# A change to a kernel

A Trainium2 kernel in raw Bass. Each change is traced through the code before it is run; then its result is given, and at the end why.

## The inputs

From the reference program:

~~~python
D_MODEL = 1024
BATCH = 1
SEQ = 512
DEPTH = 1
HEAD_DIM = 64
N_RWKV_HEADS = 8
RWKV_WIDTH = N_RWKV_HEADS * HEAD_DIM
DECAY_LORA = 64
AAA_LORA = 64
GATE_LORA = 128
GN_EPS = 64e-5
N_Q_HEADS = 8
N_KV_HEADS = 2
Q_PER_KV = N_Q_HEADS // N_KV_HEADS
ATTN_WIDTH = N_Q_HEADS * HEAD_DIM
KV_WIDTH = N_KV_HEADS * HEAD_DIM
WINDOW = 128
BLOCK = 128
RWKV_COLS = 3 * RWKV_WIDTH + DECAY_LORA + AAA_LORA + GATE_LORA
ATTN_COLS = ATTN_WIDTH + 2 * KV_WIDTH
IN_COLS = RWKV_COLS + ATTN_COLS
MIX_WIDTH = RWKV_WIDTH + ATTN_WIDTH
D_FF = 2816
NORM_EPS = 1e-5
_first_inputs = first_inputs
_narrow_inputs = first_inputs
CHUNK = 64
D_RNN = 1280
RNN_HEADS = 20
RNN_HEAD_DIM = D_RNN // RNN_HEADS
CONV_WIDTH = 4
LRU_C = 8.0
D_SGU = 1024
SGU_GROUPS = 8
SGU_GROUP_DIM = D_SGU // SGU_GROUPS
SGU_BLOCK = 128
N_BRANCH = 2
D_FF_2 = 4 * D_MODEL
D_IN = 2 * D_RNN + 2 * D_SGU + N_BRANCH * D_MODEL
EPS = 1e-6
_first_inputs_2 = second_inputs
_narrow_inputs_2 = second_inputs
DEPTH_3 = 2
def setup_inputs(seed=0):
    out = dict(first_inputs(seed))
    for name, value in second_inputs(seed + 1).items():
        if name != "x":
            out[name + "_2"] = value
    for name, value in third_inputs(seed + 2).items():
        if name != "x":
            out[name + "_3"] = value
    return out
def setup_inputs(seed=0):
    import zlib
    import numpy as np
    out = dict(_drawn_inputs(seed))
    spreads = {}
    factors = {}
    for name, (base, spread) in spreads.items():
        noise = np.random.default_rng([zlib.crc32(name.encode()), seed]).standard_normal(out[name].shape)
        drawn = base * np.exp(spread * noise) if base else spread * noise
        out[name] = jnp.asarray(drawn.astype(out[name].dtype))
    for name, factor in factors.items():
        out[name] = (out[name] * factor).astype(out[name].dtype)
    return out
~~~

## The kernel

This version passes the check below. Parts that the changes do not touch are left out, as marked.

~~~python
from contextlib import ExitStack
import numpy as np
# ... lines 3 to 8 stand in the diff
P = 128
# ... lines 10 to 17 stand in the diff
HEAD = 64
RW_HEADS = 8
PAIRS = RW_HEADS // 2
LC = 64
NLC = T // LC
# ... lines 23 to 29 left out
RNNC = 1280 // P
# ... lines 31 to 34 left out
S5_N = T // S5_L
SSD_H, SSD_REP = 16, 8
CH = 128
# ... lines 38 to 61 stand in the diff
    ("norm_ffn1", 8), ("norm_mix", 8), ("b_in_attn", 6), ("shift_mix", 14), ("w0", 4), ("a0", 4),
    ("k_k", 4), ("k_a", 4), ("r_k", 4), ("ln_w", 4), ("ln_b", 4), ("norm_ffn2", 8), ("norm_final", 8),
    ("norm_mix_g", 8), ("conv_w", 40), ("conv_b", 10), ("lru_b_a", 10), ("lru_b_x", 10), ("lru_lambda", 10),
# ... lines 65 to 73 left out
N_VEC = _n
# ... lines 75 to 86 left out
def block1_consts():
    i = np.arange(P)
    m = pair_masks()
    parts = [("head_ones", ((i[:, None] // HEAD) == (i[None, :] // HEAD)).astype(np.float32)),
# ... lines 91 to 105 left out
def block2_consts():
    chunk = np.arange(P) // 64
# ... lines 108 to 114 left out
def block3_consts():
# ... lines 116 to 120 left out
    last = np.zeros((P, P), np.float32)
# ... lines 122 to 125 left out
def block4_consts():
# ... lines 127 to 134 left out
    parts = [("rotate", rot)]
# ... lines 136 to 141 left out
    for h in range(RET_H):
        parts.append((f"q_decay{h}", np.tile(np.exp(lg[h] * (i + 1.0)), (P, 1)).astype(f)))
    parts.append(("k_decay", np.exp(lg[None, :] * (CH - 1.0 - i)[:, None]).astype(f)))
    parts.append(("chunk_decay", np.tile(np.exp(lg * CH)[None, :], (P, 1)).astype(f)))
    return parts
CONSTS = {1: block1_consts, 2: block2_consts, 3: block3_consts, 4: block4_consts}
def const_columns(which):
    at, out = 0, {}
# ... lines 150 to 153 left out
class Steps:
    def __init__(self, eng, sem):
        self.eng, self.sem, self.base, self.n, self.i, self.per = eng, sem, 0, 0, None, 0
    def loop(self, i, per):
        self.base, self.i, self.per, self.n = self.base + self.n, i, per, 0
# ... lines 159 to 163 left out
    def then(self, ins):
        ins.then_inc(self.sem, 1)
        self.n += 1
        self.eng.wait_ge(self.sem, self.value())
class Core:
    def __init__(self, nc, ctx, dram, which):
# ... lines 170 to 189 stand in the diff
        self.norm = {n: self.sem(f"norm_{n}") for n in ("squared", "summed", "var", "inv", "rstd", "consts")}
        self.const_loads = 0
        self.norms = 0
        self.block_sems = []
    def sem(self, name):
        s = self.nc.alloc_semaphore(name)
        self.block_sems.append(s)
        return s
# ... lines 198 to 203 left out
    def const(self, which, name, part=slice(None)):
        at, n = const_columns(which)[0][name]
        return self.cst[part, at:at + n]
    def const_load(self, eng, which, signal):
        n = const_columns(which)[1]
        eng.dma_start(self.cst[:, 0:n], self.dram[f"consts{which}"]).then_inc(signal, 16)
    def width_of(self, s):
        for g in self.gemms.values():
            if g.first <= s < g.first + g.n:
                return g.width
        raise ValueError(s)
    def one_load(self, sp, s, r, width, wait):
        if wait is not None:
            sp.wait_ge(self.products_done, wait)
        sp.dma_start(self.weight_ring[:, r, 0:width], self.dram["weights"][s, :, 0:width])\
            .then_inc(self.slot_loaded[r], 16)
# ... lines 220 to 222 left out
    def stream(self, sp, g):
        lo, hi = g.first + RING, g.first + g.n
        rounds = max(0, hi - lo) // RING
        if rounds > 0:
            with sp.Fori(0, rounds) as i:
                for j in range(RING):
# ... lines 229 to 262 stand in the diff
        if rounds > 1:
            with pe.Fori(0, rounds - 1) as i:
                round_of(i, body, body)
# ... lines 266 to 275 stand in the diff
                eng.wait_ge(self.products_done, g.first + (b + 1) * g.q)
                set_ = l % sets
                read(b, [self.acc[:, set_ * mb + m, :] for m in range(mb)], set_)
        rounds = g.blocks // per
        if rounds > 0:
            with eng.Fori(0, rounds) as i:
# ... lines 282 to 284 left out
def start_stage(core, block0):
    nc = core.nc
    loaded, eye_zero = core.sem("inputs_loaded"), core.sem("eye_zeroed")
    with nc.Block(no_gpsimd_drain=True) as block:
        @block.sync
        def _(sp):
            sp.dma_start(core.x[:, :, :], core.dram["x"]).then_inc(loaded, 16)
            sp.dma_start(core.vec[:, :], core.dram["vectors"]).then_inc(loaded, 16)
            core.first_loads(sp)
            core.const_load(sp, block0, loaded)
            sp.wait_ge(loaded, 48)
        @block.gpsimd
        def _(pool):
            nc.gpsimd.memset(core.ones[:, :], 1.0)
            nc.gpsimd.memset(core.eye[:, :], 0.0).then_inc(eye_zero, 1)
# ... lines 300 to 306 stand in the diff
    nth = core.norms
    core.norms += 1
    dst = core.h if dst is None else dst
    with nc.Block(no_gpsimd_drain=True) as block:
        @block.sync
        def _(sp):
            if load_consts:
                core.const_load(sp, load_consts, consts_in)
                core.const_loads += 16
                sp.wait_ge(consts_in, core.const_loads)
        @block.scalar
        def _(act):
            for c in range(DC):
                nc.scalar.activation(core.p[:, c, :], core.x[:, c, :], ACT.Square).then_inc(squared, 1)
            act.wait_ge(inv_ready, nth + 1)
            nc.scalar.activation(core.rstd[:, :], core.rstd[:, :], ACT.Sqrt).then_inc(rstd_ready, 1)
        @block.tensor
        def _(pe):
            for c in range(DC):
                pe.wait_ge(squared, DC * nth + c + 1)
                mm = pe.matmul(core.acc[:, 0, :], core.ones[:, :], core.p[:, c, :], start=(c == 0), stop=(c == DC - 1))
            mm.then_inc(summed, 1)
        @block.vector
        def _(dve):
            dve.wait_ge(summed, nth + 1)
            nc.vector.tensor_scalar(core.rstd[:, :], core.acc[:, 0, :], 1.0 / D, eps, ALU.mult, ALU.add).then_inc(var_ready, 1)
            dve.wait_ge(var_ready, nth + 1)
            nc.vector.reciprocal(core.rstd[:, :], core.rstd[:, :]).then_inc(inv_ready, 1)
            dve.wait_ge(rstd_ready, nth + 1)
            for c in range(DC):
                nc.vector.scalar_tensor_tensor(out=dst[:, c, :], in0=core.x[:, c, :], scalar=core.vcol(gain[0], gain[1] + c),
# ... lines 338 to 401 stand in the diff
        "shift_step", "lora_act", "lora_mm", "lora_read", "lora_loaded", "zeroed"))
    lora = p[:, 20:23, :]
# ... lines 404 to 407 left out
        def _(sp):
            sp.dma_start(lora, core.dram["lora"]).then_inc(lora_loaded, 16)
        @block.gpsimd
        def _(pool):
            nc.gpsimd.memset(bd_zero, 0.0).then_inc(zeroed, 1)
            pool.wait_ge(zeroed, 1)
# ... lines 414 to 451 left out
    nc, p, scr, h, acc = core.nc, core.p, core.scr, core.h, core.acc
# ... lines 453 to 459 left out
    et, gt, ft, at = two(33), two(35), two(37), two(39)
# ... lines 461 to 466 left out
    chunks = lambda a: a.rearrange("p (c t) -> p c t", t=LC)
    small = core.small
# ... lines 469 to 475 left out
    eye = core.eye[:, :]
# ... lines 477 to 654 left out
def attention_stage(core):
    nc, p, scr, h, acc, small = core.nc, core.p, core.scr, core.h, core.acc, core.small
# ... lines 657 to 668 left out
    with nc.Block(no_gpsimd_drain=True) as block:
        sinks_in = core.sem("at_sinks")
        @block.sync
        def _(sp):
            sp.dma_start(sinks, core.dram["sinks"].partition_broadcast(P)).then_inc(sinks_in, 16)
            sp.wait_ge(sinks_in, 16)
        @block.gpsimd
        def _(pool):
            nc.gpsimd.memset(kdup[:, :, 0:AB], 0.0)
            nc.gpsimd.memset(vtok[:, 0, :], 0.0)
            nc.gpsimd.memset(qz, 0.0).then_inc(q["biased"], 1)
# ... lines 680 to 723 left out
        def _(act):
            with act.Fori(0, NAB) as n:
                act.wait_ge(q["max"], n + 1)
                for hd in range(Q_HEADS):
                    nc.scalar.activation(sc[:, hd, :], sc[:, hd, :], ACT.Exp, bias=nmx[:, hd:hd + 1], accum_out=rs[:, hd:hd + 1])
                nc.scalar.activation(es, es, ACT.Exp).then_inc(q["exp"], 1)
        @block.tensor
        def _(pe):
# ... lines 732 to 738 left out
            with pe.Fori(0, NAB) as n:
# ... lines 740 to 758 left out
                for c in range(4):
                    ins = pe.transpose(acc[:, 1, c * AB:(c + 1) * AB], otok[:, c * AB:(c + 1) * AB], core.eye[:, :])
                ins.then_inc(q["ot"], 1)
BAND0 = const_columns(1)[0]["band0"][0]
# ... lines 763 to 778 stand in the diff
    mine.then(v.tensor_scalar(e, x, 0.0, None, ALU.min))
    ins = v.tensor_tensor(e, e, m, ALU.subtract)
# ... lines 781 to 798 left out
def rnn_stage(core):
    nc, p, scr, h, acc, small = core.nc, core.p, core.scr, core.h, core.acc, core.small
    names = ("step", "sp_dve", "sp_act", "weights", "conv", "gates", "r", "i", "exped", "decay", "half", "root", "gelu")
    q = {s: core.sem(f"rnn_{s}") for s in names}
# ... lines 803 to 812 left out
        def _(sp):
            sp.dma_start(core.cst[:, 128:128 + 2 * RNNC * P], core.dram["lru_w"]).then_inc(q["weights"], 16)
            sp.wait_ge(q["weights"], 16)
# ... lines 816 to 895 left out
def sgu_stage(core):
    nc, p, scr, h, acc = core.nc, core.p, core.scr, core.h, core.acc
# ... lines 898 to 904 left out
    blocks = lambda a: a.rearrange("p (n t) -> p n t", t=P)
    with nc.Block(no_gpsimd_drain=True) as block:
        @block.sync
        def _(sp):
            sp.dma_start(wt, core.dram["sgu_w"]).then_inc(q["loaded"], 16)
            sp.dma_start(scr[:, 0:2, :].rearrange("p a t -> p (a t)"), core.dram["sgu_b"].partition_broadcast(P)).then_inc(q["loaded"], 16)
        @block.gpsimd
        def _(pool):
            pool.wait_ge(q["loaded"], 32)
            nc.gpsimd.tensor_tensor(wt, wt, core.const(2, "sgu_mask").unsqueeze(1).to_broadcast([P, SGU_G, P]), ALU.mult).then_inc(q["masked"], 1)
# ... lines 915 to 937 left out
        def _(act):
# ... lines 939 to 947 left out
            for g in range(SGU_G):
                act.wait_ge(q["turned"], g + 1)
                s.activation(vt[:, :, g * P:(g + 1) * P], blocks(acc[:, g % 4, :]), ACT.Copy).then_inc(q["turned_read"], 1)
        @block.tensor
        def _(pe):
# ... lines 953 to 967 left out
            for g in range(SGU_G):
                pe.wait_ge(q["turned_read"], g + 1)
                if g >= 4:
                    pe.wait_ge(q["mixed_read"], g - 3)
# ... lines 972 to 978 stand in the diff
    with nc.Block(no_gpsimd_drain=True) as block:
# ... lines 980 to 990 stand in the diff
                    c = b * mb + m
                    if first:
                        ins = nc.vector.tensor_tensor(p[:, 36 + c, :], banks[m], p[:, gate + c, :], ALU.mult)
                    else:
                        t = scr[:, s * mb + m, :]
                        ins = nc.vector.tensor_tensor(t, banks[m], p[:, gate + c, :], ALU.mult)
                ins.then_inc(core.acc_free, 1)
                if not first:
                    dve.wait_ge(core.acc_free, core.blocks_read + b + 1)
                    for m in range(mb):
# ... lines 1001 to 1053 stand in the diff
        def _(sp):
# ... lines 1055 to 1067 stand in the diff
            def read(b, banks, s):
# ... lines 1069 to 1078 stand in the diff
    q = {s: core.sem(f"sd_{s}") for s in names}
    R = slice(0, SSD_H)
# ... lines 1081 to 1090 left out
        def _(pool):
            nc.gpsimd.memset(scr[:, 1, :], 0.0)
            nc.gpsimd.memset(scr[:, 3, :], 0.0).then_inc(q["zeroed"], 1)
# ... lines 1094 to 1150 left out
    nc, p, scr, h, acc, small = core.nc, core.p, core.scr, core.h, core.acc, core.small
# ... lines 1152 to 1235 left out
        def _(act):
            with act.Fori(0, NCH) as n:
                for b in range(4):
                    act.wait_ge(q["seg"], 4 * n + b + 1)
                    nc.scalar.activation(mt[:, 4 * b:4 * b + 4, :], mt[:, 4 * b:4 * b + 4, :], ACT.Exp).then_inc(q["exp"], 1)
# ... lines 1241 to 1274 left out
    nc, p, scr, h, acc = core.nc, core.p, core.scr, core.h, core.acc
# ... lines 1276 to 1290 left out
        def _(pe):
            for c in range(8):
                pe.wait_ge(q["sq"], c + 1)
                ins = pe.matmul(acc[:, c // 4, :], core.ones[:, :], h[:, c, :], start=(c % 4 == 0), stop=(c % 4 == 3))
            ins.then_inc(q["sum"], 1)
# ... lines 1296 to 1318 left out
    nc, p, scr, cst = core.nc, core.p, core.scr, core.cst
# ... lines 1320 to 1346 left out
        def _(pool):
            for c in range(DC):
                nc.gpsimd.tensor_copy(spread[:, c, :].rearrange("p (l n) -> p l n", l=S5_L),
                                      p[:, S5U + c, :].rearrange("p (n l) -> p l n", l=S5_L)).then_inc(q["lifted"], 1)
# ... lines 1351 to 1421 left out
def s5_state_stage(core):
    nc, p, scr, h, acc, cst = core.nc, core.p, core.scr, core.h, core.acc, core.cst
# ... lines 1424 to 1429 left out
    NB = 8
    rows = lambda a: a.rearrange("p a (g s i) -> p (a g) s i", g=4, i=S5_IN)
    cols = lambda a: a.rearrange("p a (g c) -> p (a g) c", g=4)
# ... lines 1433 to 1467 left out
        def _(act):
            with act.Fori(0, S5_G // NB) as c:
                act.wait_ge(q["rt"], c + 1)
                nc.scalar.activation(cols(rt), acc[:, 0:2, :].rearrange("p a (g c) -> p (a g) c", g=4), ACT.Copy).then_inc(q["rt_read"], 1)
# ... lines 1472 to 1487 left out
def s5_output_stage(core):
    nc, p, scr, h, acc, cst = core.nc, core.p, core.scr, core.h, core.acc, core.cst
# ... lines 1490 to 1493 left out
    NB = 8
# ... lines 1495 to 1506 left out
    last = core.small[:, 0:NB * S5_IN].rearrange("p (g o) -> p g o", o=S5_IN)
    lift = core.dram["lift"].rearrange("(g o) (l n) -> l o g n", o=S5_IN, l=S5_L)
    with nc.Block(no_gpsimd_drain=True) as block:
# ... lines 1510 to 1522 left out
        def _(pool):
            nc.gpsimd.memset(cpad, 0.0)
            nc.gpsimd.memset(bpad, 0.0).then_inc(q["zeroed"], 1)
# ... lines 1526 to 1548 left out
        def _(act):
            def rounds(i, first):
# ... lines 1551 to 1576 left out
def s5_skip_stage(core):
    nc, p = core.nc, core.p
    step = core.sem("s5_skipped")
    with nc.Block(no_gpsimd_drain=True) as block:
        @block.vector
        def _(dve):
            for c in range(DC):
                by_token = lambda a: a.rearrange("p (n l) -> p n l", l=S5_L)
                u = by_token(p[:, S5U + c, :])
                nc.vector.scalar_tensor_tensor(out=u, in0=u, scalar=core.vcol("s5_d", c), in1=p[:, 36 + c, :].rearrange("p (l n) -> p n l", l=S5_L),
                                               op0=ALU.mult, op1=ALU.add).then_inc(step, 1)
        @block.scalar
        def _(act):
            nc.scalar.activation(p[:, Z:Z + DC, :], p[:, Z:Z + DC, :], ACT.Silu)
            for c in range(DC):
                act.wait_ge(step, c + 1)
# ... lines 1593 to 1616 stand in the diff
                nc.vector.tensor_tensor(t, t, p[:, bass.ds(S5U + b * mb, mb), :], ALU.mult).then_inc(step, 1)
# ... lines 1618 to 1624 stand in the diff
    ssd_prepare_stage(core)
    ssd_stage(core)
    ssd_gate_stage(core)
    s5_discretize_stage(core)
    s5_state_stage(core)
# ... lines 1630 to 1636 stand in the diff
    nc, p, scr, acc = core.nc, core.p, core.scr, core.acc
    names = ("rot", "sin", "cos", "turned")
    q = {s: core.sem(f"rr_{s}") for s in names}
    table = lambda name, c: core.const(4, f"{name}{c % 2}")
    with nc.Block(no_gpsimd_drain=True) as block:
        @block.tensor
        def _(pe):
            for c in range(2 * DC):
                if c >= BANKS:
                    pe.wait_ge(q["sin"], c - BANKS + 1)
                pe.matmul(acc[:, c % BANKS, :], core.const(4, "rotate"), p[:, RQ + c, :], start=True, stop=True).then_inc(q["rot"], 1)
        @block.gpsimd
        def _(pool):
            for c in range(2 * DC):
                pool.wait_ge(q["rot"], c + 1)
                nc.gpsimd.tensor_tensor(p[:, RQ + c, :], p[:, RQ + c, :], table("cos", c), ALU.mult).then_inc(q["cos"], 1)
        @block.vector
        def _(dve):
            for c in range(2 * DC):
# ... lines 1656 to 1659 left out
                nc.vector.tensor_tensor(t, acc[:, c % BANKS, :], table("sin", c), ALU.mult).then_inc(q["sin"], 1)
# ... lines 1661 to 1663 left out
def retention_stage(core):
    nc, p, scr, h, acc, small = core.nc, core.p, core.scr, core.h, core.acc, core.small
# ... lines 1666 to 1675 left out
    with nc.Block(no_gpsimd_drain=True) as block:
        @block.gpsimd
        def _(pool):
            def chunk(n, first=False, last=False):
# ... lines 1680 to 1689 left out
        def _(act):
            s = nc.scalar
            def chunk(n, first=False, last=False):
# ... lines 1693 to 1762 left out
        def _(pe):
            mm = pe.matmul
            def chunk(n, first=False, last=False):
# ... lines 1766 to 1780 left out
                for pair in range(0, RET_H, 2):
                    for hd in (pair, pair + 1):
                        for j in range(0 if first else 2):
                            mm(acc[:, 4 + hd, :], q_now[:, 2 * hd + j, :], state(hd)[:, j, :], start=(j == 0), stop=False)
                        mm(acc[:, 4 + hd, :], s_t[:, hd, :], value(hd, n), start=first, stop=True).then_inc(q["o"], 1)
# ... lines 1786 to 1798 left out
            chunk(0, first=True)
            with pe.Fori(1, NCH - 1) as n:
                chunk(n)
            chunk(NCH - 1, last=True)
# ... lines 1803 to 1813 stand in the diff
    def fill(name, *mats):
        g = gemms.get(name)
        if g is None:
            return
        cols = g.cols // len(mats)
        for b in range(g.blocks):
            for sub in range(g.q):
                slot = out[g.first + b * g.q + sub, :, 0:g.width].reshape(P, g.kc, g.cols)
                for j, w in enumerate(mats):
                    part = w[sub * g.kc * P:(sub + 1) * g.kc * P, b * cols:(b + 1) * cols]
# ... lines 1824 to 1845 left out
def lay_vectors(inputs):
# ... lines 1847 to 1855 left out
    cols = [a[src[name]].reshape(k, P) for name, k in VECTORS]
# ... lines 1857 to 1872 left out
    wdt = np.zeros((DC, P, P), np.float32)
# ... lines 1874 to 1896 left out
def build(nc, dram, out, run, which=None):
    dram = dict(dram, lift=nc.dram_tensor("lift", (D, T), F32, kind="Internal").ap())
    with ExitStack() as ctx:
        core = Core(nc, ctx, dram, which)
# ... lines 1901 to 1918 left out
        def _(sp):
            sp.dma_start(out, core.x[:, :, :]).then_inc(stored, 16)
            sp.wait_ge(stored, 16)
def kernel(**inputs):
# ... lines 1923 to 1926 left out
    dram = {n: nc.dram_tensor(f"in_{n}", a.shape, F32, kind="ExternalInput").ap() for n, a in arrays.items()}
# ... lines 1928 to 1932 left out
~~~

## The check

Each version is built for the chip and then run in the instruction-level simulator with its race detector on. The run must end, and the outputs must be finite and agree with the reference within bounds. A version can fail by a data race, a semaphore race, a deadlock, NaN or inf, wrong values, a read of memory that it has not written, or a refusal by the build. The simulator fills memory that was never written with NaN and refuses most reads of bytes that still belong to an earlier tile.

## Change 1, to the kernel above

~~~diff
--- before.py
+++ after.py
@@ -3,6 +3,7 @@
 import concourse.bass as bass
 from concourse import mybir
 F32 = mybir.dt.float32
+F32R = mybir.dt.float32r
 ALU = mybir.AluOpType
 ACT = mybir.ActivationFunctionType
 AX = mybir.AxisListType
@@ -10,8 +11,9 @@
 T = 512
 D = 1024
 DC = D // P
-SLOT = 2048
+SLOT = 1408
 RING = 4
+AHEAD = 2
 BANKS = 8
 FF = 2816
 FFC = FF // P
@@ -38,24 +40,38 @@
 NCH = T // CH
 RET_H, RET_QK, RET_V = 4, 256, 512
 class Gemm:
-    def __init__(self, first, blocks, q, kc, cols):
+    def __init__(self, first, blocks, q, kc, cols, by_token):
+        self.by_token = by_token
         self.first, self.blocks, self.q, self.kc, self.cols = first, blocks, q, kc, cols
         self.n = blocks * q
         self.width = kc * cols
+        self.body = max(8, 2 * q)
+        self.per = self.body // q
+        self.mb = T // P if by_token else cols // P
+        self.sets = min(self.per, BANKS // self.mb)
+class Operand:
+    def __init__(self, core, n, x, hi, lo=None):
+        self.n = n
+        self.x = lambda k: x(core, k)
+        self.hi = lambda k: hi(core.r, k)
+        self.lo = lambda k: (lo or x)(core.r, k)
+class Rounded:
+    pass
 STREAM = [
-    ("ffn1_up", FF // P, 1, DC, 2 * P), ("ffn1_down", DC, 2, FFC // 2, P),
-    ("mix_in", 10, 1, DC, 2 * P), ("mix_out", 4, 1, DC, 2 * P),
-    ("ffn2_up", FF // P, 1, DC, 2 * P), ("ffn2_down", DC, 2, FFC // 2, P),
-    ("b2_in", 26, 1, DC, 2 * P), ("branch_a", 4, 2, RNNC // 2, 2 * P), ("branch_b", 4, 1, DC, 2 * P),
-    ("b2_out", 4, 1, DC, 2 * P), ("mlp_up", 16, 1, DC, 2 * P), ("mlp_down", 4, 4, DC, 2 * P),
-    ("ab_in", 18, 1, DC, 2 * P), ("s5_glu", 4, 1, DC, 2 * P), ("ab_out", 4, 2, DC, 2 * P),
-    ("ret_qk", 8, 1, DC, 2 * P), ("ret_v", 8, 1, DC, 2 * P), ("ret_g", 8, 1, DC, 2 * P), ("ret_out", 4, 2, DC, 2 * P),
+    ("ffn1_up", FF // P, 2, 4, 2 * P), ("ffn1_down", DC, 2, FFC // 2, P),
+    ("mix_in", 10, 2, 4, 2 * P), ("mix_out", 4, 2, 4, 2 * P),
+    ("ffn2_up", FF // P, 2, 4, 2 * P), ("ffn2_down", DC, 2, FFC // 2, P),
+    ("b2_in", 26, 2, 4, 2 * P), ("branch_a", 4, 2, RNNC // 2, 2 * P), ("branch_b", 4, 2, 4, 2 * P),
+    ("b2_out", 4, 2, 4, 2 * P), ("mlp_up", 16, 2, 4, 2 * P), ("mlp_down", 4, 8, 4, 2 * P),
+    ("ab_in", 18, 2, 4, 2 * P), ("s5_glu", 4, 2, 4, 2 * P), ("ab_out", 4, 4, 4, 2 * P),
+    ("ret_qk", 8, 2, 4, 2 * P), ("ret_v", 8, 2, 4, 2 * P), ("ret_g", 8, 2, 4, 2 * P), ("ret_out", 4, 4, 4, 2 * P),
 ]
+BY_TOKEN = ("ret_v",)
 def lay_stream(which):
     gemms, at = {}, 0
     for name, blocks, q, kc, cols in STREAM:
         if which is None or name in which:
-            gemms[name] = Gemm(at, blocks, q, kc, cols)
+            gemms[name] = Gemm(at, blocks, q, kc, cols, name in BY_TOKEN)
             at += blocks * q
     return gemms, at
 VECTORS = [
@@ -170,20 +186,29 @@
         self.nc, self.ctx, self.dram = nc, ctx, dram
         self.block_sems = []
         self.gemms, self.n_slots = lay_stream(which)
-        sb = lambda name, shape: ctx.enter_context(nc.sbuf_tensor(name, shape, F32))
-        self.x = sb("x", [P, DC, T])
-        self.h = sb("h", [P, DC, T])
-        self.p = sb("p", [P, 52, T])
-        self.weight_ring = sb("weight_ring", [P, RING, SLOT])
-        self.vec = sb("vec", [P, N_VEC])
-        self.cst = sb("cst", [P, 4352])
-        self.eye = sb("eye", [P, P])
-        self.ones = sb("ones", [P, P])
-        self.rstd = sb("rstd", [P, T])
-        self.scr = sb("scr", [P, 8, T])
-        self.small = sb("small", [P, 640])
+        shapes = dict(
+            x=[P, DC, T],
+            h=[P, DC, T],
+            p=[P, 52, T],
+            weight_ring=[P, RING, SLOT],
+            weight_hi=[P, AHEAD, SLOT],
+            vec=[P, N_VEC],
+            cst=[P, 3980],
+            eye=[P, P], ones=[P, P], rstd=[P, T], scr=[P, 8, T], small=[P, 256])
+        self.r, at = Rounded(), nc.sbuf_base
+        place = {}
+        for name, shape in shapes.items():
+            place[name] = nc.alloc_sbuf_tensor_at(name, shape, F32, offset=at), nc.alloc_sbuf_tensor_at(f"{name}_r", shape, F32R, offset=at)
+            at += 4 * int(np.prod(shape[1:]))
+        self.x, self.h, self.p, self.weight_ring, self.weight_hi, self.vec, self.cst, self.eye, self.ones, self.rstd, self.scr, self.small = (
+            place[n][0] for n in shapes)
+        self.r.h, self.r.p, self.r.weight_ring, self.r.weight_hi, self.r.cst, self.r.scr = (
+            place[n][1] for n in ("h", "p", "weight_ring", "weight_hi", "cst", "scr"))
         self.acc = ctx.enter_context(nc.psum_tensor("acc", [P, BANKS, T], F32))
         self.slot_loaded = [self.sem(f"slot{r}_loaded") for r in range(RING)]
+        self.weights_rounded, self.weights_split = self.sem("weights_rounded"), self.sem("weights_split")
+        self.input_rounded, self.input_split = self.sem("input_rounded"), self.sem("input_split")
+        self.inputs = 0
         self.products_done = self.sem("products_done")
         self.acc_free = self.sem("acc_free")
         self.blocks_read = 0
@@ -229,34 +254,98 @@
                     self.one_load(sp, lo + i * RING + j, (lo + j) % RING, g.width, g.first + 1 + i * RING + j)
         for s in range(lo + rounds * RING, min(hi + RING, self.n_slots)):
             self.one_load(sp, s, s % RING, self.width_of(s), s - RING + 1)
-    def product(self, pe, g, rhs, by_token=False):
-        mb = g.cols // P
-        body = RING if g.q < RING else 2 * RING
-        sets = min(body // g.q, BANKS // mb)
+    def round_slot(self, act, s, r, ahead, width, turn, used=None):
+        act.wait_ge(self.slot_loaded[r], turn)
+        if used is not None:
+            act.wait_ge(self.products_done, used)
+        self.nc.scalar.activation(self.r.weight_hi[:, ahead, 0:width], self.weight_ring[:, r, 0:width], ACT.Copy)\
+            .then_inc(self.weights_rounded, 1)
+    def rest_slot(self, pool, s, r, ahead, width):
+        raw, rest, hi = (m[:, n, 0:width] for m, n in ((self.weight_ring, r), (self.r.weight_ring, r), (self.r.weight_hi, ahead)))
+        pool.wait_ge(self.weights_rounded, s + 1)
+        self.nc.gpsimd.tensor_tensor(rest, raw, hi, ALU.subtract).then_inc(self.weights_split, 1)
+    def round_parts(self, act, g, op, read=None):
+        mb, per, sets, body = g.mb, g.per, g.sets, g.body
+        turn = lambda s: 16 * (s // RING + 1)
+        def inputs(sub):
+            for k in range(sub * g.kc, (sub + 1) * g.kc):
+                self.nc.scalar.activation(op.hi(k), op.x(k), ACT.Copy).then_inc(self.input_rounded, 1)
+        def round_of(i, at, n):
+            for b in range(n):
+                for sub in range(g.q):
+                    done = g.first + (at + b) * g.q + sub + 1
+                    s = done + 1
+                    if i is None and s < min(g.first + g.n + 1, self.n_slots):
+                        self.round_slot(act, s, s % RING, s % AHEAD, self.width_of(s), turn(s), done)
+                    elif i is not None:
+                        self.round_slot(act, s + i * body, s % RING, s % AHEAD, g.width, turn(s) + i * (16 * body // RING), done + i * body)
+                    if op is not None and i is None and at + b == 0 and sub + 2 < g.q:
+                        inputs(sub + 2)
+                if read is not None:
+                    block_ = at + b if i is None else at + b + i * per
+                    act.wait_ge(self.products_done, g.first + (block_ + 1) * g.q)
+                    set_ = b % sets
+                    read(block_, [self.acc[:, set_ * mb + m, :] for m in range(mb)], set_)
+        if op is not None:
+            inputs(0)
+        second = g.first + 1
+        self.round_slot(act, second, second % RING, second % AHEAD, g.width, turn(second), second - 1 if second > 1 else None)
+        if op is not None:
+            inputs(1)
+        rounds = -(-g.blocks // per)
+        round_of(None, 0, min(per, g.blocks))
+        if rounds > 2:
+            with act.Fori(0, rounds - 2) as i:
+                round_of(i, per, per)
+        if rounds > 1:
+            round_of(None, (rounds - 1) * per, g.blocks - (rounds - 1) * per)
+    def rest_weights(self, pool, g):
+        lo, hi = g.first + 1, g.first + g.n
+        rounds = (hi - lo) // RING
+        if rounds > 0:
+            with pool.Fori(0, rounds) as i:
+                for s in range(lo, lo + RING):
+                    self.rest_slot(pool, i * RING + s, s % RING, s % AHEAD, g.width)
+        for s in range(lo + rounds * RING, min(hi + 1, self.n_slots)):
+            self.rest_slot(pool, s, s % RING, s % AHEAD, self.width_of(s))
+    def rest_input(self, dve, op):
+        for k in range(op.n):
+            dve.wait_ge(self.input_rounded, self.inputs + k + 1)
+            self.nc.vector.tensor_tensor(op.lo(k), op.x(k), op.hi(k), ALU.subtract).then_inc(self.input_split, 1)
+    def end_product(self, g, op, fresh=True):
+        self.blocks_read += g.blocks
+        self.inputs += op.n if fresh else 0
+    def product(self, pe, g, op, fresh=True):
+        mb, body, sets, by_token = g.mb, g.body, g.sets, g.by_token
+        def parts(out, w, x, start, stop):
+            for n, (wp, xp) in enumerate(((w[0], x[0]), (w[0], x[1]), (w[1], x[0]))):
+                a, b = (xp, wp) if by_token else (wp, xp)
+                mm = pe.matmul(out, a, b, start=start and n == 0, stop=stop and n == 2)
+            return mm
         def round_of(i, at, n):
             for j in range(n):
                 s, b, sub = at + j, (at + j) // g.q if i is None else None, j % g.q
                 local = j // g.q
-                r = (g.first + s) % RING
-                turn = 16 * ((g.first + s) // RING + 1)
-                pe.wait_ge(self.slot_loaded[r], turn if i is None else turn + i * (16 * body // RING))
+                r, ahead = (g.first + s) % RING, (g.first + s) % AHEAD
+                ready = g.first + s + 1
+                pe.wait_ge(self.weights_split, ready if i is None else ready + i * body)
                 if sub == 0 and (i is not None or b >= sets):
                     freed = self.blocks_read + s // g.q - sets + 1
-                    pe.wait_ge(self.acc_free, freed if i is None else freed + i * (body // g.q))
-                if by_token:
-                    for n in range(T // P):
-                        at_bank = n * g.cols
-                        out = self.acc[:, (local % sets) * mb + at_bank // T, at_bank % T:at_bank % T + g.cols]
-                        for k in range(g.kc):
-                            mm = pe.matmul(out, rhs(k)[:, n * P:(n + 1) * P], self.weight_ring[:, r, k * g.cols:(k + 1) * g.cols],
-                                           start=(k == 0), stop=(k == g.kc - 1))
-                for m in range(0 if by_token else mb):
-                    bank = (local % sets) * mb + m
+                    pe.wait_ge(self.acc_free, freed if i is None else freed + i * g.per)
+                bank0 = (local % sets) * mb
+                for m in range(mb):
                     for k in range(g.kc):
-                        at_w = k * g.cols + m * P
-                        mm = pe.matmul(self.acc[:, bank, :], self.weight_ring[:, r, at_w:at_w + P],
-                                       rhs(sub * g.kc + k), start=(sub == 0 and k == 0),
-                                       stop=(sub == g.q - 1 and k == g.kc - 1))
+                        kx = sub * g.kc + k
+                        if fresh and b == 0 and m == 0:
+                            pe.wait_ge(self.input_split, self.inputs + kx + 1)
+                        first, last = kx == 0, sub == g.q - 1 and k == g.kc - 1
+                        if by_token:
+                            w_at, x_at = slice(k * g.cols, (k + 1) * g.cols), slice(m * P, (m + 1) * P)
+                        else:
+                            w_at, x_at = slice(k * g.cols + m * P, k * g.cols + m * P + P), slice(0, T)
+                        out = self.acc[:, bank0 + m, 0:g.cols if by_token else T]
+                        mm = parts(out, (self.r.weight_hi[:, ahead, w_at], self.r.weight_ring[:, r, w_at]),
+                                   (op.hi(kx)[:, x_at], op.lo(kx)[:, x_at]), first, last)
                 mm.then_inc(self.products_done, 1)
         rounds = g.n // body
         round_of(None, 0, min(body, g.n))
@@ -266,10 +355,7 @@
         if g.n > body and g.n % body:
             round_of(None, rounds * body, g.n % body)
     def drain(self, eng, g, read):
-        mb = g.cols // P
-        body = RING if g.q < RING else 2 * RING
-        per = body // g.q
-        sets = min(per, BANKS // mb)
+        mb, per, sets = g.mb, g.per, g.sets
         def round_of(i, at, n):
             for l in range(n):
                 b = at + l if i is None else at + l + i * per
@@ -300,7 +386,11 @@
             pool.wait_ge(eye_zero, 1)
             nc.gpsimd.affine_select(out=core.eye[:, :], in_=core.eye[:, :], compare_op=ALU.not_equal, fill=1.0,
                                     base=0, pattern=[[-1, P]], channel_multiplier=1).then_inc(eye_zero, 1)
+            core.rest_slot(pool, 0, 0, 0, core.width_of(0))
             pool.wait_ge(eye_zero, 2)
+        @block.scalar
+        def _(act):
+            core.round_slot(act, 0, 0, 0, core.width_of(0), 16)
 def norm_stage(core, gain, eps, dst=None, load_consts=None):
     nc = core.nc
     squared, summed, var_ready, inv_ready, rstd_ready, consts_in = core.norm.values()
@@ -338,64 +428,87 @@
                                                in1=core.rstd[:, :], op0=ALU.mult, op1=ALU.mult)
 def swiglu_up_stage(core, name):
     nc, g = core.nc, core.gemms[name]
-    acc_free, silu_ready = core.acc_free, core.sem(f"{name}_silu")
+    op = Operand(core, DC, lambda m, k: m.h[:, k, :], lambda m, k: m.p[:, 44 + k, :])
+    silu_ready = core.sem(f"{name}_silu")
     with nc.Block(no_gpsimd_drain=True) as block:
         @block.sync
         def _(sp):
             core.stream(sp, g)
+        @block.gpsimd
+        def _(pool):
+            core.rest_weights(pool, g)
         @block.tensor
         def _(pe):
-            core.product(pe, g, lambda k: core.h[:, k, :])
+            core.product(pe, g, op)
         @block.scalar
         def _(act):
             def read(b, banks, s):
                 nc.scalar.activation(core.scr[:, s, :], banks[0], ACT.Silu).then_inc(silu_ready, 1)
-            core.drain(act, g, read)
-        @block.vector
-        def _(dve):
+            core.round_parts(act, g, op, read)
+        @block.vector
+        def _(dve):
+            core.rest_input(dve, op)
             def read(b, banks, s):
                 dve.wait_ge(silu_ready, b + 1)
-                nc.vector.tensor_tensor(core.p[:, b, :], core.scr[:, s, :], banks[1], ALU.mult).then_inc(acc_free, 1)
+                nc.vector.tensor_tensor(core.p[:, b, :], core.scr[:, s, :], banks[1], ALU.mult).then_inc(core.acc_free, 1)
             core.drain(dve, g, read)
-    core.blocks_read += g.blocks
-def residual_stage(core, name, scale, rhs):
+    core.end_product(g, op)
+def residual_stage(core, name, scale, op):
     nc, g = core.nc, core.gemms[name]
-    acc_free = core.acc_free
     mb = g.cols // P
     with nc.Block(no_gpsimd_drain=True) as block:
         @block.sync
         def _(sp):
             core.stream(sp, g)
+        @block.gpsimd
+        def _(pool):
+            core.rest_weights(pool, g)
         @block.tensor
         def _(pe):
-            core.product(pe, g, rhs)
-        @block.vector
-        def _(dve):
+            core.product(pe, g, op)
+        @block.scalar
+        def _(act):
+            core.round_parts(act, g, op)
+        @block.vector
+        def _(dve):
+            core.rest_input(dve, op)
             def read(b, banks, s):
                 for m in range(mb):
                     xc = core.x[:, b * mb + m, :]
                     ins = nc.vector.scalar_tensor_tensor(out=xc, in0=banks[m], scalar=scale, in1=xc, op0=ALU.mult, op1=ALU.add)
-                ins.then_inc(acc_free, 1)
+                ins.then_inc(core.acc_free, 1)
             core.drain(dve, g, read)
-    core.blocks_read += g.blocks
-def project_stage(core, name, at=0, func=ACT.Copy, by_token=False):
+    core.end_product(g, op)
+def project_stage(core, name, at=0, func=ACT.Copy, fresh=True):
     nc, g = core.nc, core.gemms[name]
+    op = Operand(core, DC, lambda m, k: m.h[:, k, :], lambda m, k: m.scr[:, k, :])
     mb = g.cols // P
     with nc.Block(no_gpsimd_drain=True) as block:
         @block.sync
         def _(sp):
             core.stream(sp, g)
+        @block.gpsimd
+        def _(pool):
+            core.rest_weights(pool, g)
         @block.tensor
         def _(pe):
-            core.product(pe, g, lambda k: core.h[:, k, :], by_token)
+            core.product(pe, g, op, fresh)
+        @block.vector
+        def _(dve):
+            if fresh:
+                core.rest_input(dve, op)
         @block.scalar
         def _(act):
             def read(b, banks, s):
+                if g.by_token:
+                    to = core.p[:, bass.ds(at + b * mb, mb), :].rearrange("p a (n c) -> p (a n) c", c=g.cols)
+                    nc.scalar.activation(to, core.acc[:, s * g.mb:(s + 1) * g.mb, 0:g.cols], func).then_inc(core.acc_free, 1)
+                    return
                 for m in range(mb):
                     ins = nc.scalar.activation(core.p[:, at + b * mb + m, :], banks[m], func)
                 ins.then_inc(core.acc_free, 1)
-            core.drain(act, g, read)
-    core.blocks_read += g.blocks
+            core.round_parts(act, g, op if fresh else None, read)
+    core.end_product(g, op, fresh)
 def rwkv_lora_stage(core):
     nc, p, scr, h, acc = core.nc, core.p, core.scr, core.h, core.acc
     step, act_in, done, read, lora_loaded, zeroed = (core.sem(f"rw_{s}") for s in (
@@ -763,16 +876,16 @@
 def block1(core):
     norm_stage(core, ("norm_ffn1", 0), 1e-5)
     swiglu_up_stage(core, "ffn1_up")
-    residual_stage(core, "ffn1_down", 0.5, lambda k: core.p[:, k, :])
+    residual_stage(core, "ffn1_down", 0.5, Operand(core, FFC, lambda m, k: m.p[:, k, :], lambda m, k: m.p[:, FFC + k, :]))
     norm_stage(core, ("norm_mix", 0), 1e-5)
     project_stage(core, "mix_in")
     rwkv_lora_stage(core)
     rwkv_stage(core)
     attention_stage(core)
-    residual_stage(core, "mix_out", 1.0, lambda k: core.h[:, k, :])
+    residual_stage(core, "mix_out", 1.0, Operand(core, DC, lambda m, k: m.h[:, k, :], lambda m, k: m.scr[:, k, :]))
     norm_stage(core, ("norm_ffn2", 0), 1e-5)
     swiglu_up_stage(core, "ffn2_up")
-    residual_stage(core, "ffn2_down", 0.5, lambda k: core.p[:, k, :])
+    residual_stage(core, "ffn2_down", 0.5, Operand(core, FFC, lambda m, k: m.p[:, k, :], lambda m, k: m.p[:, FFC + k, :]))
 def softplus_steps(nc, mine, x, m, e, t, d, act_wait, act_signal, n):
     v = nc.vector
     mine.then(v.tensor_scalar(m, x, 0.0, None, ALU.max))
@@ -972,7 +1085,7 @@
                 for n in range(4):
                     ins = pe.matmul(acc[:, 4 + g % 4, n * P:(n + 1) * P], vt[:, n, g * P:(g + 1) * P], wt[:, g, :], start=True, stop=True)
                 ins.then_inc(q["mixed"], 1)
-def gated_stage(core, name, first, gate, rhs):
+def gated_stage(core, name, first, gate, op):
     nc, g, p, scr = core.nc, core.gemms[name], core.p, core.scr
     mb = g.cols // P
     step = None if first else core.sem(f"{name}_step")
@@ -980,11 +1093,18 @@
         @block.sync
         def _(sp):
             core.stream(sp, g)
+        @block.gpsimd
+        def _(pool):
+            core.rest_weights(pool, g)
         @block.tensor
         def _(pe):
-            core.product(pe, g, rhs)
-        @block.vector
-        def _(dve):
+            core.product(pe, g, op)
+        @block.scalar
+        def _(act):
+            core.round_parts(act, g, op)
+        @block.vector
+        def _(dve):
+            core.rest_input(dve, op)
             mine = None if first else Steps(dve, step)
             def read(b, banks, s):
                 for m in range(mb):
@@ -1001,53 +1121,61 @@
                         c = b * mb + m
                         nc.vector.tensor_tensor(p[:, 36 + c, :], p[:, 36 + c, :], scr[:, s * mb + m, :], ALU.add)
             core.drain(dve, g, read)
-    core.blocks_read += g.blocks
+    core.end_product(g, op)
 def relu2_stage(core, name):
     nc, g, p, scr = core.nc, core.gemms[name], core.p, core.scr
     mb = g.cols // P
+    op = Operand(core, DC, lambda m, k: m.h[:, k, :], lambda m, k: m.p[:, 44 + k, :])
     relu = core.sem(f"{name}_relu")
     with nc.Block(no_gpsimd_drain=True) as block:
         @block.sync
         def _(sp):
             core.stream(sp, g)
+        @block.gpsimd
+        def _(pool):
+            core.rest_weights(pool, g)
         @block.tensor
         def _(pe):
-            core.product(pe, g, lambda k: core.h[:, k, :])
+            core.product(pe, g, op)
         @block.scalar
         def _(act):
             def read(b, banks, s):
                 for m in range(mb):
                     ins = nc.scalar.activation(scr[:, s * mb + m, :], banks[m], ACT.Relu)
                 ins.then_inc(relu, 1)
-            core.drain(act, g, read)
-        @block.vector
-        def _(dve):
+            core.round_parts(act, g, op, read)
+        @block.vector
+        def _(dve):
+            core.rest_input(dve, op)
             def read(b, banks, s):
                 dve.wait_ge(relu, b + 1)
                 t = scr[:, s * mb:s * mb + mb, :]
                 nc.vector.tensor_tensor(p[:, bass.ds(b * mb, mb), :], t, t, ALU.mult).then_inc(core.acc_free, 1)
             core.drain(dve, g, read)
-    core.blocks_read += g.blocks
+    core.end_product(g, op)
 def block2(core):
     norm_stage(core, ("norm_mix_g", 0), 1e-6, load_consts=2)
     project_stage(core, "b2_in")
     rnn_stage(core)
     sgu_stage(core)
-    gated_stage(core, "branch_a", True, 36, lambda k: core.p[:, k, :])
-    gated_stage(core, "branch_b", False, 44, lambda k: core.p[:, 20 + k, :])
-    residual_stage(core, "b2_out", 1.0, lambda k: core.p[:, 36 + k, :])
+    gated_stage(core, "branch_a", True, 36, Operand(core, RNNC, lambda m, k: m.p[:, k, :], lambda m, k: m.h[:, k, :] if k < DC else m.scr[:, k - DC, :]))
+    gated_stage(core, "branch_b", False, 44, Operand(core, DC, lambda m, k: m.p[:, 20 + k, :], lambda m, k: m.h[:, k, :]))
+    residual_stage(core, "b2_out", 1.0, Operand(core, DC, lambda m, k: m.p[:, 36 + k, :], lambda m, k: m.h[:, k, :]))
     norm_stage(core, ("norm_ffn_g", 0), 1e-6)
     relu2_stage(core, "mlp_up")
-    residual_stage(core, "mlp_down", 1.0, lambda k: core.p[:, k, :])
+    part = lambda m, k: m.p[:, 32 + k, :] if k < 20 else m.h[:, k - 20, :] if k < 28 else m.scr[:, k - 28, :]
+    residual_stage(core, "mlp_down", 1.0, Operand(core, 32, lambda m, k: m.p[:, k, :], part))
 C3_DT = const_columns(3)[1]
 C3_HEADS = C3_DT + DC * P
 C3_SKIP = C3_HEADS + 2
 C3_END = C3_SKIP + DC
 Z, S5U, XS, SB, SC = 0, 16, 24, 32, 34
 def ab_in_stage(core):
-    nc, g, p, acc = core.nc, core.gemms["ab_in"], core.p, core.acc
-    loaded, dt_done = core.sem("dt_loaded"), core.sem("dt_done")
-    wdt = core.cst[:, C3_DT:C3_DT + DC * P].rearrange("p (k m) -> p k m", m=P)
+    nc, g, p, scr, acc = core.nc, core.gemms["ab_in"], core.p, core.scr, core.acc
+    op = Operand(core, DC, lambda m, k: m.h[:, k, :], lambda m, k: m.scr[:, k, :])
+    loaded, dt_done, dt_split = core.sem("dt_loaded"), core.sem("dt_done"), core.sem("dt_split")
+    wdt, wdt_lo = (m.cst[:, C3_DT:C3_DT + DC * P].rearrange("p (k m) -> p k m", m=P) for m in (core, core.r))
+    wdt_hi = core.r.p[:, 36:38, :].rearrange("p a (k m) -> p (a k) m", m=P)
     mb = g.cols // P
     with nc.Block(no_gpsimd_drain=True) as block:
         @block.sync
@@ -1055,13 +1183,24 @@
             sp.dma_start(core.cst[:, C3_DT:C3_DT + DC * P], core.dram["w_dt"]).then_inc(loaded, 16)
             sp.dma_start(core.cst[:, C3_HEADS:C3_END], core.dram["ssd_small"]).then_inc(loaded, 16)
             core.stream(sp, g)
+        @block.gpsimd
+        def _(pool):
+            core.rest_weights(pool, g)
+            pool.wait_ge(loaded, 32)
+            nc.gpsimd.tensor_copy(wdt_hi, wdt).then_inc(dt_split, 1)
+            pool.wait_ge(dt_split, 1)
+            nc.gpsimd.tensor_tensor(wdt_lo, wdt, wdt_hi, ALU.subtract).then_inc(dt_split, 1)
+        @block.vector
+        def _(dve):
+            core.rest_input(dve, op)
         @block.tensor
         def _(pe):
-            core.product(pe, g, lambda k: core.h[:, k, :])
-            pe.wait_ge(loaded, 32)
+            core.product(pe, g, op)
+            pe.wait_ge(dt_split, 2)
             pe.wait_ge(core.acc_free, core.blocks_read + g.blocks)
             for k in range(DC):
-                ins = pe.matmul(acc[:, 0, :], wdt[:, k, :], core.h[:, k, :], start=(k == 0), stop=(k == DC - 1))
+                for n, (w, x) in enumerate(((wdt_hi, op.hi), (wdt_hi, op.lo), (wdt_lo, op.hi))):
+                    ins = pe.matmul(acc[:, 0, :], w[:, k, :], x(k), start=(k == 0 and n == 0), stop=(k == DC - 1 and n == 2))
             ins.then_inc(dt_done, 1)
         @block.scalar
         def _(act):
@@ -1069,10 +1208,10 @@
                 for m in range(mb):
                     ins = nc.scalar.activation(p[:, b * mb + m, :], banks[m], ACT.Copy)
                 ins.then_inc(core.acc_free, 1)
-            core.drain(act, g, read)
+            core.round_parts(act, g, op, read)
             act.wait_ge(dt_done, 1)
             nc.scalar.activation(core.scr[:, 0, :], acc[:, 0, :], ACT.Copy)
-    core.blocks_read += g.blocks
+    core.end_product(g, op)
 def ssd_prepare_stage(core):
     nc, p, scr, h, acc, small = core.nc, core.p, core.scr, core.h, core.acc, core.small
     names = ("step", "conv", "silu", "sp_dve", "sp_act", "a", "turned", "sums", "last", "exps", "zeroed")
@@ -1593,24 +1732,29 @@
                 nc.scalar.activation(p[:, S5U + c, :], p[:, S5U + c, :], ACT.Gelu_apprx_tanh)
 def s5_glu_stage(core):
     nc, g, p, scr = core.nc, core.gemms["s5_glu"], core.p, core.scr
+    op = Operand(core, DC, lambda m, k: m.p[:, S5U + k, :], lambda m, k: m.h[:, k, :], lambda m, k: m.p[:, 44 + k, :])
     gate, step = core.sem("glu_gate"), core.sem("glu_step")
     mb = g.cols // P
     with nc.Block(no_gpsimd_drain=True) as block:
         @block.sync
         def _(sp):
             core.stream(sp, g)
+        @block.gpsimd
+        def _(pool):
+            core.rest_weights(pool, g)
         @block.tensor
         def _(pe):
-            core.product(pe, g, lambda k: p[:, S5U + k, :])
+            core.product(pe, g, op)
         @block.scalar
         def _(act):
             def read(b, banks, s):
                 for m in range(mb):
                     ins = nc.scalar.activation(scr[:, s * mb + m, :], banks[m], ACT.Sigmoid, bias=core.vcol("s5_glu_b", b * mb + m))
                 ins.then_inc(gate, 1)
-            core.drain(act, g, read)
-        @block.vector
-        def _(dve):
+            core.round_parts(act, g, op, read)
+        @block.vector
+        def _(dve):
+            core.rest_input(dve, op)
             def read(b, banks, s):
                 dve.wait_ge(gate, b + 1)
                 t = scr[:, s * mb:s * mb + mb, :]
@@ -1618,7 +1762,7 @@
                 dve.wait_ge(step, b + 1)
                 nc.vector.tensor_tensor(p[:, bass.ds(36 + b * mb, mb), :], t, p[:, bass.ds(Z + b * mb, mb), :], ALU.mult).then_inc(core.acc_free, 1)
             core.drain(dve, g, read)
-    core.blocks_read += g.blocks
+    core.end_product(g, op)
 def block3_first(core):
     norm_stage(core, ("layer_norm", 0), 1e-6, load_consts=3)
     ab_in_stage(core)
@@ -1630,7 +1774,8 @@
     s5_output_stage(core)
     s5_skip_stage(core)
     s5_glu_stage(core)
-    residual_stage(core, "ab_out", 1.0, lambda k: core.p[:, 36 + k, :] if k < DC else core.p[:, XS + k - DC, :])
+    residual_stage(core, "ab_out", 1.0, Operand(core, 2 * DC, lambda m, k: m.p[:, 36 + k, :] if k < DC else m.p[:, XS + k - DC, :],
+                                                 lambda m, k: m.h[:, k, :] if k < DC else m.scr[:, k - DC, :]))
 RQ, RK, RV, RG, RO = 0, DC, 2 * DC, 4 * DC, 6 * DC
 RET_C = RET_V // P
 def ret_rotate_stage(core):
@@ -1803,11 +1948,11 @@
 def block3_second(core):
     norm_stage(core, ("layer_norm", DC), 1e-6, load_consts=4)
     project_stage(core, "ret_qk")
-    project_stage(core, "ret_v", at=RV, by_token=True)
-    project_stage(core, "ret_g", at=RG, func=ACT.Silu)
+    project_stage(core, "ret_v", at=RV, fresh=False)
+    project_stage(core, "ret_g", at=RG, func=ACT.Silu, fresh=False)
     ret_rotate_stage(core)
     retention_stage(core)
-    residual_stage(core, "ret_out", 1.0, lambda k: core.p[:, RG + k, :])
+    residual_stage(core, "ret_out", 1.0, Operand(core, 2 * DC, lambda m, k: m.p[:, RG + k, :], lambda m, k: m.p[:, k, :]))
 def lay_weights(which, inputs):
     gemms, n = lay_stream(which)
     out = np.zeros((n, P, SLOT), np.float32)
~~~

### Trace

1. The hunks, in order.
 - Constants: `F32R`; `SLOT` 2048→1408; `AHEAD = 2`. `Gemm` gains `body/per/mb/sets`. Kc is halved and q doubled in most of `STREAM`. `Operand` has x, hi and lo.
 - `Core`: manual placement with F32 and F32R names on the same bytes; `cst` 4352→3980, `small` 640→256; new `weight_hi`; four new semaphores.
 - Streaming: `round_slot` (ACT), `rest_slot` (Pool), `round_parts`, `rest_weights`, `rest_input` (DVE). `product` now issues three matmuls per piece.
 - Start stage: slot 0 is rounded and split.
 - Stages: every gemm stage gets Pool and ACT work, and DVE work too except with `fresh=False`. Hi parts go to p, h or scr. `ab_in` splits `wdt`. `ret_v` gets one bank per token group. `ret_v` and `ret_g` use `fresh=False`.

2. Space in bytes per partition.
 - New: x, h, scr 49152; p 106496; ring 22528; weight_hi 11264; cst 15920; eye, ones, rstd 3072; small 1024. The sum is 209456 plus vec.
 - Old: 49152 + 106496 + 32768 + 17408 + 3072 + 2560 = 211456 plus vec.
 - The new total is 2000 bytes smaller with the same base, so it fits. Each size is a multiple of 4, so operands start aligned.

3. Do the smaller `small` and `cst` still hold their users? `rnn_stage` reaches column 128 + 20·128 = 2688, which is below 3980. `rows` in the S5 state stage splits 512 columns into 4·s·i, so L·IN looks like 128 and `NB * S5_IN` is at most a few hundred. The other uses of `small`, and the widths of the constant blocks, are left out, so this stays an unseen risk.

4. Slot widths: 4·256 = 1024, 11·128 = 1408, 5·256 = 1280. All are ≤ 1408. kc·q matches op.n: 8, 22, 10, 8, 32 (8·4) and 16 (4·4). `fill` uses `g.q` and `g.kc`, so the layout follows.

5. ACT weight rounding for ffn1_up (first 0, q 2, body 8, per 4, 22 blocks).
 - Slot 0 is rounded in the start stage with turn 16. `second` = 1 has used None.
 - Block 0, sub 0: done 1, s 2, wait `products_done` ≥ 1, then write weight_hi[0]. Slot 0, its last user, is then finished.
 - rounds = 6. The loop runs 4 trips with at 4. Trip 0, b 0: done 9, s 10, ring slot 2, ahead 0, turn 16·3 = 48. The last trip ends at done 8 + 7 + 24 + 1 = 40, s 41, inside the gemm.
 - The last round starts at block 20 with 2 blocks: s = 42, 43, 44. Done 44 gives s 45, which fails `s < 45`. Slot 44, the next gemm's first, is thus rounded, and `width_of(44)` gives 1408.
 - The next stage starts with second 45, waiting `products_done` ≥ 44, so slot 43 is finished. No slot is skipped or doubled.

6. Pool: lo 1, hi 44, rounds 43//4 = 10 cover slots 1 to 40, then `range(41, 45)` covers 41 to 44. Each waits `weights_rounded` ≥ s + 1, and `weights_split` reaches 45. The product of slot s waits for s + 1. The counts agree.

7. Ring reuse. SP reloads slot s−4's bytes after `products_done` ≥ s−3. PE's product waited on Pool's split, and Pool waited on ACT's round, so both readers and the in-place writer are ordered. Two loads of one slot are never in flight together, because the second is issued after ACT saw the first's full 16.

8. Can ACT and PE block each other? PE's slot k+1 needs round k+1, and ACT issues that after `products_done` ≥ k, so PE always has one slot ahead. A drain in `round_parts` waits on all q slots of block b, which the last round_slot of the block already waited for, except in a gemm's last block, where PE needs no further round. PE's block b+1 needs block b+1−sets freed, with sets ≥ 2. For ret_v (mb 4, sets 2), block 2 waits `blocks_read` + 1, and ACT freed block 0 after its products. The cycle does not exist. At a gemm's end, slot hi needs its load, whose wait is `products_done` ≥ hi−3; that is met.

9. Inputs. `inputs(0)` and `inputs(1)` come before the rounds; `inputs(sub + 2)` follows in block 0. For mlp_down (q 8), sub 5 issues `inputs(7)` after slot 5 of the gemm is done; PE's slot 6 needs `inputs(6)`, issued at sub 4. DVE splits 32 operands in order before draining. PE has only block 0 in sub 0..7 before needing all of them, and with sets 2 it can run on. `input_split` waits are `inputs + kx + 1`, with single incrementers, so no semaphore race.

10. Overlaps of hi and lo regions with live data.
 - ffn up: hi p44–51, output p0–21, scr 0–3. ffn down: x p0–21, hi p22–43.
 - b2_in: hi scr, output p0–51. branch_a: hi h0–7 and scr0–1; the first read uses no scr. branch_b: hi h, while scr serves DVE. b2_out: hi h.
 - mlp_up: output p0–31, hi p44–51, scr 0–7. mlp_down: hi p32–51, h0–7, scr0–3, disjoint from x p0–31.
 - s5_glu: x p16–23 stays whole, because lo goes to p44–51; DVE still multiplies by the raw u. Hi h, output p36–43.
 - ab_out: x p36–43 and p24–31, hi h and scr. ret_out: x p32–47, hi p0–15.
 No pair overlaps.

11. Does overwriting h with its rest hurt a later reader? In ab_in the dt product uses `op.hi` and `op.lo`. The ret projections reuse scr and h, and the `read` of `project_stage` writes only p. Whether the unseen lora lines read h is not shown; the shift has 14 columns, which matches 1792 projected values in p. This closes on widths.

12. In-place rest: ACT reads x and writes hi, then increments; DVE waits `input_rounded` ≥ k + 1 before writing lo over x. PE waits for the split. The lo operand is F32R, written by DVE or Pool under that name; hi is written by ACT (by Pool for `wdt_hi`). Each matmul has both operands F32R from compute writes, none directly from DMA. The Trainium skill's VectorE page warns about two SBUF inputs in different quadrants; all start at partition 0.

13. The `ab_in` dt tail: Pool waits loaded 32 for both DMAs, copies to p36–37 (1024 columns = 8·128), waits 1, then subtracts in place. ACT output ends at p35. PE waits `dt_split` 2 and all blocks freed before bank 0. ACT overwrites scr0 only after `dt_done`, when every read of scr hi is over.

14. PSUM for ret_v: each token group has its own bank, `acc[:, bank0 + m, 0:256]`, with start only at kx 0, n 0. The Trainium skill's PSUM page says a `first_mm` clears bits over the whole bank, and no other group is open there. The drain reads 4 banks × 256 into [P, 4, 256], and n·256 lands in the old places. Three terms are hi·hi, hi·lo and lo·hi; the dropped lo·lo is tiny.

15. Pool now works inside blocks with `no_gpsimd_drain=True`. Could its last write leak past a block? The last split of slot hi is awaited by PE in the next gemm through `weights_split`, and SP's reload follows that product. `dt_split` is awaited by PE in its own stage. The four new semaphores of `Core` are made before `self.block_sems = []` is reset, so they stay off the per-block list.

16. PE rounds: n 44, body 8, rounds 5, tail 4 from slot 40. In the loop, freed = `blocks_read` + 4 − 4 + 1 + 4i for block 4 + 4i, which is right. per is a multiple of sets everywhere (4/4, 4/2, 2/2), so ACT, DVE and PE agree on banks.

17. Weighing: no printed line fails. The riskiest new access is ACT's write into the two-deep `weight_hi`, closed by `act.wait_ge(self.products_done, used)` with used = s − 1. What remains open is the unseen use of `small` and `cst` (a build refusal), and builder rules on F32R. The forecast is a pass.

Verdict before the run: it passes the check (chance of passing: 78 in 100).

### Result

The version was refused by the build.

~~~text
AssertionError: SBUF tensor x_49 offset=16481 not aligned to 32
  line 2074, in kernel: build(nc, dram, out, whole)
  line 2045, in build: core = Core(nc, ctx, dram, which)
  line 201, in __init__: place[name] = nc.alloc_sbuf_tensor_at(name, shape, F32, offset=at), nc.alloc_sbuf_tensor_at(f"{name}_r", shape, F32R, offset=at)
~~~

## Trying a fix

The build refuses the first tensor placed, `x`, because its offset 16481 is not a multiple of 32. `x` leads `shapes`, so 16481 is `nc.sbuf_base`, taken unrounded by `self.r, at = Rounded(), nc.sbuf_base`; 16481 is 515·32 + 1. Before the change `nc.sbuf_tensor` chose the addresses; the hand placement set the fault off. Step 2 argued from sizes that are multiples of 4. The same slip waits further on: `cst` takes 3980·4 = 15920 bytes, 497·32 + 16, so `at += 4 * int(np.prod(shape[1:]))` would misplace `eye`, and `vec`, whose width is not printed, likely leaves a remainder too. A repair can round every offset up. Rounding at the top of the loop serves the base and all later tensors, and both names of a tensor keep one address.

~~~diff
--- before.py
+++ after.py
@@ -199,4 +199,5 @@
         place = {}
         for name, shape in shapes.items():
+            at = -(-at // 32) * 32
             place[name] = nc.alloc_sbuf_tensor_at(name, shape, F32, offset=at), nc.alloc_sbuf_tensor_at(f"{name}_r", shape, F32R, offset=at)
             at += 4 * int(np.prod(shape[1:]))
~~~

`x` moves to 16512, and every later offset is a multiple of 32. Padding costs 31 bytes at the base, at most 28 after `vec` and 16 after `cst`, well inside the 2000 bytes that the change saved. What the refusal hid is the rest of the change: unseen users of `cst` and `small`, rules on F32R operands, and the ordering of the new semaphores. The placement fault should be gone; a second fault is possible, but a pass is likelier. Chance of passing: 77 in 100.

The patched version was refused by the build.

~~~text
DOES NOT COMPILE: (TensorTensor: I-8517)Source Kernel "kernel:"File "kernel.py",line 315 [INTERNAL_ERROR] [NCC_IBIR228] State buffer allocation failed: total size of tensors that need to be allocated in state buffer to execute I-8517 exceeds state buffer per-partition capacity.
Total accessed bytes per partition: 229384
Tensor details:
p_53: 106496 Bytes per Partition and total of: 13631488 Bytes in SB
h_r_52: 16384 Bytes per Partition and total of: 2097152 Bytes in SB
p_r_54: 106496 Bytes per Partition and total of: 13631488 Bytes in SB
SB partition size: 229376
[cut]
~~~

### A second try, on top of the first

The first fault is gone: all tensors are placed, and another that it hid now shows. Line 315 is the `tensor_tensor(op.lo(k), op.x(k), op.hi(k), ...)` of `rest_input`. The build adds up every tensor name that an instruction touches, whole: `p` 106496, `p_r` 106496 and `h_r` 16384; its total, 229384, exceeds 229376 by 8. The change gave all 52 columns of `p` a second name, so the same bytes count twice. Rests with x and lo in `p` and hi in `h` or `scr` meet this: `branch_a`, `branch_b`, `b2_out`, `mlp_down`, `ab_out`, `s5_glu`. A repair has to shrink one name. Ending `p_r` at 51 columns saves 2048 bytes in all of them, and only four operands name column 51; they move to free columns.

~~~diff
--- before.py
+++ after.py
@@ -200,5 +200,6 @@
         for name, shape in shapes.items():
             at = -(-at // 32) * 32
-            place[name] = nc.alloc_sbuf_tensor_at(name, shape, F32, offset=at), nc.alloc_sbuf_tensor_at(f"{name}_r", shape, F32R, offset=at)
+            rounded = [P, shape[1] - 1, T] if name == "p" else shape
+            place[name] = nc.alloc_sbuf_tensor_at(name, shape, F32, offset=at), nc.alloc_sbuf_tensor_at(f"{name}_r", rounded, F32R, offset=at)
             at += 4 * int(np.prod(shape[1:]))
         self.x, self.h, self.p, self.weight_ring, self.weight_hi, self.vec, self.cst, self.eye, self.ones, self.rstd, self.scr, self.small = (
@@ -430,5 +431,5 @@
 def swiglu_up_stage(core, name):
     nc, g = core.nc, core.gemms[name]
-    op = Operand(core, DC, lambda m, k: m.h[:, k, :], lambda m, k: m.p[:, 44 + k, :])
+    op = Operand(core, DC, lambda m, k: m.h[:, k, :], lambda m, k: m.p[:, 43 + k, :])
     silu_ready = core.sem(f"{name}_silu")
     with nc.Block(no_gpsimd_drain=True) as block:
@@ -1127,5 +1128,5 @@
     nc, g, p, scr = core.nc, core.gemms[name], core.p, core.scr
     mb = g.cols // P
-    op = Operand(core, DC, lambda m, k: m.h[:, k, :], lambda m, k: m.p[:, 44 + k, :])
+    op = Operand(core, DC, lambda m, k: m.h[:, k, :], lambda m, k: m.p[:, 43 + k, :])
     relu = core.sem(f"{name}_relu")
     with nc.Block(no_gpsimd_drain=True) as block:
@@ -1165,5 +1166,5 @@
     norm_stage(core, ("norm_ffn_g", 0), 1e-6)
     relu2_stage(core, "mlp_up")
-    part = lambda m, k: m.p[:, 32 + k, :] if k < 20 else m.h[:, k - 20, :] if k < 28 else m.scr[:, k - 28, :]
+    part = lambda m, k: m.p[:, 32 + k, :] if k < 19 else m.h[:, k - 19, :] if k < 27 else m.scr[:, k - 27, :]
     residual_stage(core, "mlp_down", 1.0, Operand(core, 32, lambda m, k: m.p[:, k, :], part))
 C3_DT = const_columns(3)[1]
@@ -1734,5 +1735,5 @@
 def s5_glu_stage(core):
     nc, g, p, scr = core.nc, core.gemms["s5_glu"], core.p, core.scr
-    op = Operand(core, DC, lambda m, k: m.p[:, S5U + k, :], lambda m, k: m.h[:, k, :], lambda m, k: m.p[:, 44 + k, :])
+    op = Operand(core, DC, lambda m, k: m.p[:, S5U + k, :], lambda m, k: m.h[:, k, :], lambda m, k: m.p[:, 44 + k, :] if k < 7 else m.p[:, SC + 1, :])
     gate, step = core.sem("glu_gate"), core.sem("glu_step")
     mb = g.cols // P
~~~

The refused instruction now names 106496 + 104448 + 16384 = 227328 bytes, under 229376 even with the 8 extra. Columns 43 to 50 lie clear of outputs 0 to 21 and 0 to 31; `mlp_down` takes one more `scr` column, unused there; column 35 has no reader in `s5_glu` or `ab_out`, and both are printed. Nothing else printed names column 51 through `p_r`. Later build rules on F32R and faults not yet simulated remain, so a pass is only likelier than not. Chance of passing: 73 in 100.

The patched version passed the check.

The run confirms that rounded offsets and the shorter `p_r` together satisfy the build, ordering and values; the patched version was not run on a chip. The patch cures both refusals for the check and gives up only column 51's F32R name. No run tested the moved columns alone, or the rounding of the base without the rounding after `vec` and `cst`. The remainder after `vec` was a guess, since `N_VEC` is left out. Were it 16, then from a rounded base `cst` and not `eye` would be misplaced; the two starts differ by 16 modulo 32, so without rounding they cannot both be aligned. Shrinking a name was one repair and not the only one: an operand whose hi parts also lie in `p`, as those of `ffn1_down` and `ret_out` do, names only `p` and `p_r` in its rest, 212992 bytes.

## Why change 1 failed

The builder requires the explicit offset of an SBUF tensor to be a multiple of 32. That rule comes from the first message. The Trainium skill's SBUF page gives a weaker condition, that an operand start at a multiple of its element size; 16481 is odd and breaks that for F32 as well.

The second rule comes from the second message: the whole sizes of the tensors that one instruction names must fit one partition, and two names on the same bytes both count. Before the change each tensor had one name.

On a chip. The build refuses this version, so no program exists and nothing reaches a chip.

The trace in hindsight. Step 2 went wrong. It closed with "Each size is a multiple of 4, so operands start aligned". That tests increments against the element size and says nothing of the starting value. The phrase "with the same base" likewise took the base for granted. What `alloc_sbuf_tensor_at` demands of `offset` went unchecked, although the change moved from an allocator that picks addresses to hand arithmetic.

The starting value is not printed in the code, but `cst=[P, 3980]` is. Its 15920 bytes were already written down in step 2, so an engineer who knew the rule of 32 could have forecast a refusal from that line alone.

Step 2 also counted the bytes under each pair of names once. That is right for the space they occupy, but the build also counts by instruction, and there `p` and its second name together leave 16384 of 229376 bytes. A whole `h` or `scr` is exactly 16384, so an in-place rest of step 12 with x in `p` and hi in `h` or `scr` had no slack at all. The extra 8 bytes could not be read from the code.

Step 17 named builder rules on F32R and the unseen use of `small` and `cst` as the open risks. It left out placement and the size of the second names, and its "no printed line fails" is false of the placement line and of the `tensor_tensor` in `rest_input`. The byte totals 209456 and 211456 recount correctly, as do the slot and semaphore counts of steps 5, 6 and 16.

To carry over. When a change replaces allocator-chosen SBUF addresses with explicit `offset=` values, test the starting base and every running offset against the builder's alignment (32 here, by the message), as well as the total and the element size. Where it gives the same bytes a second name, also add up the whole size of each name that one instruction touches.
